# A change to a kernel

A Trainium2 kernel in raw Bass. Each change is traced through the code before it is run; then its result is given, and at the end why.

## The inputs

From the reference program:

~~~python
D_MODEL = 1024
BATCH = 1
SEQ = 256
DEPTH = 1
DEC_BATCH = 8
DEC_SEQ = 4
PAST_LEN = 256
PAGE_SIZE = 128
N_HEADS = 8
HEAD_DIM = D_MODEL // N_HEADS
N_KV_HEADS = 2
GROUP = N_HEADS // N_KV_HEADS
N_IDX_HEADS = 8
IDX_DIM = 64
TOPK_MAX = 256
Q_BLOCK = 128
D_CONV = D_MODEL
CONV_WIDTH = 31
N_SUBKEYS = 128
N_EXPERTS = N_SUBKEYS * N_SUBKEYS
PEER_HEADS = 8
PEER_KEY_DIM = 256
PEER_HALF = PEER_KEY_DIM // 2
PEER_TOPK = 16
PEER_CHUNK = 256
N_ADA = 6
EPS = 1e-6
NEG_INF = -1e30
SPLITS = (N_HEADS * HEAD_DIM, N_KV_HEADS * HEAD_DIM, N_KV_HEADS * HEAD_DIM,
          N_IDX_HEADS * IDX_DIM, IDX_DIM, N_IDX_HEADS, 2 * D_CONV, 2 * D_MODEL)
D_IN = sum(SPLITS)
F32 = jnp.float32
kernel_name = 'dsa_conformer_peer_adaln_decode_step'
~~~

The reference program's inputs, by name, type and shape:

~~~text
x_prompt: float32 [1, 256, 1024]
x_sample: float32 [8, 4, 1024]
cache_k: float32 [20, 128, 2, 128]
cache_v: float32 [20, 128, 2, 128]
cache_idx_k: float32 [20, 128, 64]
state_conv: float32 [8, 30, 1024]
page_table: int32 [8, 2]
c_prompt: float32 [1, 1024]
c_sample: float32 [8, 1024]
w_ada: float32 [1024, 6144]
b_ada: float32 [6144]
g_norm1: float32 [1024]
g_norm2: float32 [1024]
w_in: float32 [1024, 6216]
g_q: float32 [128]
g_k: float32 [128]
w_o_attn: float32 [1024, 1024]
w_dw: float32 [31, 1024]
b_dw: float32 [1024]
ln_g: float32 [1024]
ln_b: float32 [1024]
w_conv_out: float32 [1024, 1024]
w_out: float32 [1024, 1024]
w_q_peer: float32 [1024, 2048]
sub_keys1: float32 [128, 128]
sub_keys2: float32 [128, 128]
u_emb: float32 [16384, 1024]
v_emb: float32 [16384, 1024]
~~~

## The kernel

This version passes the check below. Parts that the changes do not touch are left out, as marked.

~~~python
from contextlib import ExitStack
import numpy as np
import concourse.bass as bass
from concourse import mybir
P = 128
D = 1024
KC = D // P
TP, NSEQ, TD = 256, 8, 4
TS = NSEQ * TD
T = TP + TS
NQ = TP // P
NT = NQ + 1
NG = 1 + NSEQ
# ... lines 14 to 18 left out
PAGE, NPAGES = 128, 2
PAST = PAGE * NPAGES
PROMPT_TOPK = TP // 4
SAMPLE_TOPK = (PAST + TD) // 4
# ... lines 23 to 30 left out
CG = ADA_COLS // P
# ... lines 32 to 36 left out
LINEAR = (CONV + [("ki", 0)] + [("qi", n) for n in range(4)]
          + [("k", n) for n in range(KV)] + [("q", n) for n in range(H)]
          + [("gate_a", n) for n in range(KC)] + [("gate_b", n) for n in range(KC)]
# ... lines 40 to 43 left out
for key in LINEAR:
# ... lines 45 to 48 left out
CW_ADA = 32
def spread(keys, start, each, every=1):
    out, n = [], start
    for i, key in enumerate(keys):
# ... lines 53 to 67 left out
GATE_B = [("gate_b", n) for n in range(KC)]
# ... lines 69 to 71 left out
PLAN = HEAD + GATE_A + GATE_B + MERGE + REST
# ... lines 73 to 76 left out
for key in PLAN:
    if key[0] not in ("v", "turn"):
# ... lines 79 to 101 left out
for key in BANKED:
    if key[0] in ("ki", "qi", "v", "gate_a", "gate_b", "turn", "peer_q"):
        n_evac += 1
        ACT_EVAC[key] = n_evac
    if key[0] in ("k", "q"):
        n_evac += 2
        ACT_EVAC[key] = n_evac
STAGES = [("conv_a", "conv_g", "ki", "qi", "k", "q", "gate_a", "gate_b"), ("conv_out",), ("attn_out",), ("out",), ("peer_q",)]
CUT = [key for key in PLAN if any(key[0] in kinds for kinds in STAGES) and key not in (("conv_a", 0), ("conv_g", 0))]
NHEAD = CUT.index(("gate_a", 0))
KEY_AT = {POS[key]: key for key in CUT}
# ... lines 113 to 118 left out
PAGE_AT = [pos for pos in range(NFIRST * R + R, NRING) if pos - R + 1 not in ADA_AT][2::2][:NSEQ * NPAGES]
ODD = len(CUT) % 2
# ... lines 121 to 123 left out
def build(nc, a):
# ... lines 125 to 127 left out
    with ExitStack() as ctx:
# ... lines 129 to 135 left out
        pages = sb("pages", NSEQ * NPAGES, dt=i32)
# ... lines 137 to 139 left out
        big = sb("big", NBIG)
        with ExitStack() as before_gates:
# ... lines 142 to 146 left out
            ident = sb_early("ident", P)
            ones = sb_early("ones", P)
# ... lines 149 to 190 left out
        cache_k = early.take(NSEQ * NPAGES, KV, PAGE)
        cache_v = early.take(NSEQ * NPAGES, KV * P)
        i_at = early.at
        cache_i = early.take(NSEQ * NPAGES, PAGE)
        wide_at = i_at - 2 * NSEQ * NPAGES * KV * PAGE - KC * T
# ... lines 196 to 199 left out
        cvec = early.take(3, KC)
# ... lines 201 to 209 left out
        alibi_past = rz.take(NPAGES, NSEQ * H * TD)
        alibi_new = rz.take(NSEQ * H * TD)
        own = rz.take(PAST + TS)
        s_relu = rz.take(NPAGES, IH * TS)
# ... lines 214 to 216 left out
        s_iscT = rz.take(NPAGES + 1, TS)
        s_isc = rz.take(PAST + TS)
        s_sel = rz.take(PAST + TS)
# ... lines 220 to 222 left out
        s_stat = rz.take(2, 4)
# ... lines 224 to 226 left out
        s_prT = r1.take(NPAGES + 1, NSEQ * H * TD)
        s_row = r1.take(2, PAST + TS)
# ... lines 229 to 231 left out
        eps = early.take(1)
# ... lines 233 to 237 left out
        warm = isc[:, 0, 0:1]
# ... lines 239 to 244 left out
        ri = Region(big, i_at + NSEQ * NPAGES * PAGE)
# ... lines 246 to 302 left out
        lin, adab, stb, pa = ps[0:NBANK], ps[2], ps[3], ps[4:8]
# ... lines 304 to 391 left out
        idx_used = sem("idx_used")
# ... lines 393 to 395 left out
        y_normed = sem("y_normed")
        conv_ready = sem("conv_ready")
# ... lines 398 to 402 left out
        s_summed = sem("s_summed")
        s_turned = sem("s_turned")
# ... lines 405 to 448 left out
        dve_step = sem("dve_step")
# ... lines 450 to 453 left out
        def _(sp):
# ... lines 455 to 533 left out
        def _(pool):
            pool.dma_start(pages[0:1, :], a["pages"]).then_inc(pages_in, 16)
            nc.gpsimd.memset(cs, 0.0).then_inc(zeroed, 1)
            nc.gpsimd.memset(ones[:, :], 1.0).then_inc(zeroed, 1)
            nc.gpsimd.memset(eps, EPS).then_inc(zeroed, 1)
# ... lines 539 to 542 left out
            def low_tile(n):
                pool.wait_ge(lin_hi, n + 1)
                if n >= 2:
                    pool.wait_ge(tile_done, POS[CUT[n - 2]] + 1)
                nc.gpsimd.tensor_tensor(split[:, n % 2, 1], ring[:, POS[CUT[n]] % R, :], split[:, n % 2, 0].bitcast(f32),
                                        ALU.subtract).then_inc(lin_lo, 1)
            def low_tiles(kinds):
                for n, key in enumerate(CUT):
# ... lines 551 to 558 left out
            for n in range(NHEAD - 2):
# ... lines 560 to 571 left out
            for n in range(NHEAD - 2, NHEAD):
# ... lines 573 to 581 left out
            low_tiles(("gate_b",))
# ... lines 583 to 586 left out
            pool.wait_ge(lin_lo, CUT.index(("attn_out", 0)))
# ... lines 588 to 644 left out
        def _(eng):
# ... lines 646 to 648 left out
            def root(value):
                eng.wait_ge(stats, value)
                nc.scalar.activation(rstd, stb[:, 0:T], ACT.Sqrt, bias=eps, scale=1.0 / D).then_inc(stat_r, 1)
            eng.dma_start(cT, a["cT"]).then_inc(c_in, 16)
            eng.dma_start(x[:, :, :], a["xT"]).then_inc(inputs, 16)
            for dst, src in ((ident[:, :], "ident"), (iota_f, "iota"), (gnorm[:, :, :], "gnorm"), (badaT, "badaT")):
# ... lines 655 to 664 left out
            for dst, src in ((wdw, "wdw"), (cvec, "cvec")):
# ... lines 666 to 680 left out
            def cut_tile(key):
                n, at = CUT.index(key), POS[key]
                eng.wait_ge(tile_loaded[at % R], loaded(at))
                if n >= 2:
                    eng.wait_ge(lin_hi_used, n - 1)
                    eng.wait_ge(lin_lo, n - 1)
                nc.scalar.activation(split[:, n % 2, 0], ring[:, at % R, :], ACT.Copy).then_inc(lin_hi, 1)
            def cut_rhs(parts, src, k, ready, value, n=T):
                eng.wait_ge(ready, value)
                nc.scalar.activation(parts[:, 0, k * T:k * T + n], src[:, k, 0:n], ACT.Copy).then_inc(rhs_hi, 1)
            for k in range(KC):
                cut_rhs(rhs_parts, hT, k, h_ready, 3 * (k + 1))
            nc.scalar.activation(warm, eps, ACT.Sigmoid)
            for key in HEAD:
                kind, m = key[:2]
                if kind not in ("v", "turn", "ada"):
                    at = POS[key] + 1
                    while at in ADA_AT:
                        at += 1
                    if at in KEY_AT:
                        cut_tile(KEY_AT[at])
                if kind == "conv_a":
                    continue
                if kind == "ada":
                    if key[2] == R - 1:
                        group_copy(m)
                elif kind == "turn":
                    turned_copy(m)
                elif kind == "conv_g":
                    eng.wait_ge(tile_done, POS[key] + 1)
                    nc.scalar.activation(sig[:, m], lin[BANK[key]][:, 0:T], ACT.Sigmoid).then_inc(sig_ready, 1)
                    if m in (1, 2):
                        part = slice((m - 1) * KC // 2, m * KC // 2)
                        eng.dma_start(staged_s[:, part], a["stateT"][:, part]).then_inc(conv_in, 16)
                    if m == 3:
                        eng.dma_start(qkg, a["qkg"]).then_inc(conv_in, 16)
                    if m == 4:
                        eng.wait_ge(conv_in, 48)
                        nc.scalar.activation(zs[:, :, :, 0:LEFT], staged_s, ACT.Copy).then_inc(state_in, 1)
                elif kind == "ki":
                    evac(key, ki)
                elif kind == "qi":
                    evac(key, qi[:, m])
                elif kind == "v":
                    eng.wait_ge(v_done, m + 1)
                    rows = tokens(m)[1]
                    nc.scalar.activation(vtok[0:rows, m], lin[BANK[key]][0:rows, 0:VW], ACT.Copy)\
                        .then_inc(act_evac, 1)
                else:
                    n = QK.index(key)
                    evac(key, kT[:, m] if kind == "k" else q[:, m])
                    evac(key, sq_qk[n], ACT.Square)
                    if key == ("q", 3):
                        eng.wait_ge(z_ready, 2 * KC)
                        nc.scalar.activation(staged_s, zs[:, :, :, TD:TD + LEFT], ACT.Copy).then_inc(conv_staged, 1)
                        nc.scalar.activation(staged_p, zp[:, :, TP:TP + LEFT], ACT.Copy).then_inc(conv_staged, 1)
            cut_tile(("gate_a", 1))
            eng.wait_ge(conv_stored, 32)
            eng.wait_ge(qk_sums, 1)
            nc.scalar.activation(qk_rms[0:len(QK)], stb[0:len(QK), 0:T], ACT.Sqrt, bias=eps[0:len(QK)], scale=1.0 / P)\
                .then_inc(qk_root, 1)
            for n in range(NQ * IH):
                if n == 9:
                    square_all(y, y_centred, 1)
                if n == 14:
                    root(3)
                if n % 2 == 0:
                    if n:
                        cut_tile(CUT[NHEAD + n // 2 + 1])
                    evac(("gate_a", n // 2), ga[:, n // 2], ACT.Sigmoid)
                    key = GATE_A[GATE_A.index(("gate_a", n // 2)) + 1]
                    if key[0] == "turn":
                        turned_copy(key[1])
                    if n % (2 * R) == 2 * (R - 1):
                        group_copy(NFIRST + 4 + n // (2 * R))
                keys = P * (n // IH + 1)
                eng.wait_ge(idx_prod, n + 1)
                if n >= 2:
                    eng.wait_ge(idx_used, n - 1)
                nc.scalar.activation(relu[:, n % 2, 0:keys], pa[n % 2][:, 0:keys], ACT.Relu, scale=IDX_SCALE)\
                    .then_inc(idx_relu, 1)
# ... lines 762 to 767 stand in the diff
            eng.wait_ge(conv_stored, 32)
            for par in range(2):
                cols = slice(par * 128, par * 128 + 128)
                nc.scalar.activation(s_relu[:, :, cols], pa[2 + par][:, 0:256].rearrange("p (m b) -> p m b", m=NPAGES),
                                     ACT.Relu, scale=IDX_SCALE).then_inc(s_relued, 1)
                nc.scalar.activation(n_relu[0:TS, cols], pa[2 + par][0:TS, 256:384], ACT.Relu, scale=IDX_SCALE)\
# ... lines 774 to 785 stand in the diff
            cut_rhs(rhs_other, y, KC - 1, conv_ready, KC)
            hi_all = rhs_parts[:, 0].rearrange("p (k t) -> p k t", t=T)
            for n in range(NQ * H + 2):
                if n < NQ * H:
                    keys = P * (n // H + 1)
                    eng.wait_ge(row_max, n + 1)
                    nc.scalar.activation(lg[:, n % 2, 0:keys], lg[:, n % 2, 0:keys], ACT.Exp, bias=stat[:, n, 0:1],
                                         accum_out=stat[:, n, 1:2]).then_inc(exped, 1)
                    eng.wait_ge(inverse, n + 1)
                    nc.scalar.activation(lg[:, n % 2, 0:keys], lg[:, n % 2, 0:keys], ACT.Copy, scale=stat[:, n, 2:3])\
                        .then_inc(normed, 1)
                if n % 2 == 0 and n // 2 < KC:
                    if n:
                        cut_tile(("conv_out", n // 2))
                elif n == NQ * H:
                    cut_tile(("attn_out", 0))
                if 1 <= n <= NQ * H:
                    m = n - 1
                    keys = P * (m // H + 1)
                    eng.wait_ge(turned, m + 1)
                    if m >= 2:
                        eng.wait_ge(mixed, m - 1)
                    nc.scalar.activation(prT[:, m % 2, 0:keys], pa[2][:, 0:keys], ACT.Copy).then_inc(turned_copied, 1)
                if n >= 2:
                    m = n - 2
                    eng.wait_ge(mixed, m + 1)
                    nc.scalar.activation(attn[:, m % H, tokens(m // H)[0]], pa[3][:, 0:P], ACT.Copy)\
                        .then_inc(mixed_copied, 1)
                    if m >= H:
                        cut_rhs(rhs_parts, attn, m - H, mixed_copied, m + 1, TP)
                if n == 13:
                    eng.wait_ge(s_mixed_copied, 4)
                    nc.scalar.activation(hi_all[:, :, TP:T], attn[:, :, TP:T], ACT.Copy).then_inc(s_attn_hi, 1)
                if n == 5:
                    turned_copy(NGRP - 3)
                if n in (2, 4):
                    g = n // 2 - 1
                    eng.wait_ge(s_rowmax, g + 1)
                    eng.wait_ge(rhs_lo, 2 * KC)
                    nc.scalar.activation(s_row[:, g], stb[:, 0:PAST + TS], ACT.Exp, bias=s_stat[:, g, 0:1],
                                         accum_out=s_stat[:, g, 1:2]).then_inc(s_exped, 1)
            eng.wait_ge(tile_done, POS["conv_out", KC - 1] + 1)
            for n in range(1, KC + 2):
                cut_tile(("attn_out", n) if n < KC else ("out", n - KC))
                if n >= 2:
                    cut_rhs(rhs_other, ga, n - 2, merged, n - 1)
            nc.scalar.activation(warm, eps, ACT.Sqrt)
            for k in range(KC):
                if k + 2 < KC:
                    cut_tile(("out", k + 2))
                eng.wait_ge(x1_ready, 3 * k + 3)
                nc.scalar.activation(pa[0][:, 0:T] if k == 0 else y[:, k], x[:, k], ACT.Square).then_inc(squares2, 1)
            eng.wait_ge(x1_ready, 3 * KC)
            eng.dma_start(x_dram, x[:, :, :]).then_inc(x_stored, 16)
            root(4)
            cut_tile(("peer_q", 0))
            eng.wait_ge(tile_done, POS["out", KC - 1] + 1)
            eng.wait_ge(h2_ready, 1)
            nc.scalar.activation(hi_all[:, :, TP:T], h2[:, :, TP:T], ACT.Copy).then_inc(s_rhs_hi, 1)
            for k in range(KC):
                eng.wait_ge(h2_ready, k + 2)
                nc.scalar.activation(hi_all[:, k, 0:TP], h2[:, k, 0:TP], ACT.Identity, bias=mod[:, 3, k, 0:1])\
                    .then_inc(rhs_hi, 1)
            def cut_high(c, n, loaded, first=False):
                eng.wait_ge(tile_loaded[slot_of(n)], loaded)
                if not first:
                    eng.wait_ge(hi_used, c - 1)
                    eng.wait_ge(lo_ready, c - 1)
                nc.scalar.activation(split[:, (n + ODD) % 2, 0], ring[:, slot_of(n), :], ACT.Copy).then_inc(hi_ready, 1)
            def first_of(n):
                return 16 * (loads_before(n) + 1)
            eng.wait_ge(stored, 16 * 4)
            for n in range(2 * PH):
                if n + 1 < 2 * PH:
                    cut_tile(("peer_q", n + 1))
                else:
                    eng.wait_ge(x_stored, 16)
# ... lines 863 to 951 left out
            for i, k in enumerate(SHARED):
                eng.wait_ge(bank_done, k + 1)
                nc.scalar.activation(y_low[:, i], ps[k][:, TP:2 * TP], ACT.Copy, scale=gate2[:, k, 0:1]).then_inc(y_scaled, 1)
# ... lines 955 to 958 left out
        def _(dve):
# ... lines 960 to 986 left out
            for half in range(2):
                ks = slice(half * CG, (half + 1) * CG)
                dve.wait_ge(mod_turned, half + 1)
                scale, shift = (pa[half][:, i * P:(i + 1) * P].rearrange("p (c g) -> p c g", g=CW_ADA)[:, :, 0:NG]
                                for i in range(2))
                for which, turned_cols in ((1, scale), (0, shift)):
                    bias = badaT[:, which * KC + half * CG:which * KC + (half + 1) * CG]
                    step(V.tensor_tensor(mod[:, which, ks], turned_cols, bias.unsqueeze(2).to_broadcast([P, CG, NG]),
# ... lines 995 to 1022 left out
            for slot in range(first_tap(KC - 1) + CW):
# ... lines 1024 to 1026 left out
                for k in range(KC):
# ... lines 1028 to 1031 left out
                    if j == 0:
# ... lines 1033 to 1035 left out
                        ins = V.tensor_scalar(acc, zp[:, k, 0:TP], w, cvec[:, 0, k:k + 1], ALU.mult, ALU.add)
# ... lines 1037 to 1049 left out
            step(V.tensor_copy(windows[:, :, :, CW], cvec[:, 0].unsqueeze(2).to_broadcast([P, KC, NSEQ])))
# ... lines 1051 to 1065 left out
            V.tensor_copy(qk_place[0:len(QK)], ident[0:len(QK), 0:len(QK)]).then_inc(qk_low, 1)
# ... lines 1067 to 1072 left out
            for par in range(2):
                V.tensor_tensor(wi_diag[0:TS, par * 4:par * 4 + 4], wi[:, par].unsqueeze(2).to_broadcast([TS, 4, TS]),
                                ident[0:TS, 0:TS].unsqueeze(1).to_broadcast([TS, 4, TS]), ALU.mult).then_inc(s_wi, 1)
# ... lines 1076 to 1115 left out
            for k in range(KC):
                V.tensor_tensor(y[:, k], y[:, k], rstd, ALU.mult).then_inc(y_normed, 1)
# ... lines 1118 to 1121 left out
            for m in range(NPAGES):
# ... lines 1123 to 1125 left out
            V.tensor_reduce(s_iscT[:, 0:NPAGES], s_relu.rearrange("p m (a b) -> p m b a", b=TS), AX.X, ALU.add)\
                .then_inc(s_summed, 1)
            V.tensor_reduce(s_iscT[0:TS, NPAGES], n_relu[0:TS].rearrange("p (a b) -> p b a", b=TS), AX.X, ALU.add)\
                .then_inc(s_summed, 1)
            dve.wait_ge(s_turned, 1)
            keys = PAST + TS
# ... lines 1132 to 1162 left out
            V.tensor_copy(s_of[0:TS].rearrange("p (b h t) -> p b h t", h=H, t=TD),
                          seq(ident[0:TS, 0:TS]).unsqueeze(2).to_broadcast([TS, NSEQ, H, TD])).then_inc(s_q_ready, 1)
            def merge_conv(n):
                key = ("conv_out", n)
                dve.wait_ge(tile_done, POS[key] + 1)
                dve.wait_ge(act_evac, ACT_EVAC["gate_b", n])
# ... lines 1169 to 1175 left out
            def bias(n):
# ... lines 1177 to 1182 left out
            bias(0)
            for n in range(NQ * H):
# ... lines 1185 to 1193 left out
                if n + 1 < NQ * H:
                    bias(n + 1)
                if n % 2:
                    key = ("conv_out", n // 2)
                    i = CUT.index(key)
                    dve.wait_ge(lin_hi, i + 1)
                    dve.wait_ge(tile_done, POS[CUT[i - 2]] + 1)
# ... lines 1201 to 1212 left out
                if n in (1, 3):
                    g = n // 2
                    dve.wait_ge(s_rows, g + 1)
                    V.tensor_reduce(s_stat[:, g, 0:1], stb[:, 0:PAST + TS], AX.X, ALU.max, negate=True).then_inc(s_rowmax, 1)
                if n == 5:
                    for g in range(2):
                        dve.wait_ge(s_exped, g + 1)
                        step(V.reciprocal(s_stat[:, g, 2:3], s_stat[:, g, 1:2]))
                        settle()
                        V.tensor_scalar(s_row[:, g], s_row[:, g], s_stat[:, g, 2:3], None, ALU.mult).then_inc(s_normed, 1)
                if n == 6:
                    dve.wait_ge(s_back, 1)
                    V.tensor_copy(s_prT[:, 0:NPAGES], stb[:, :].rearrange("p (m r) -> p m r", m=NPAGES))\
                        .then_inc(s_back_copied, 1)
                if n == 8:
                    dve.wait_ge(s_back, 2)
                    V.tensor_copy(s_prT[0:TS, NPAGES], stb[0:TS, 0:256]).then_inc(s_back_copied, 1)
# ... lines 1230 to 1384 left out
            step(V.tensor_reduce(fold[:, :], ident[:, :].rearrange("p (g t) -> p t g", t=TS), AX.X, ALU.add))
# ... lines 1386 to 1469 left out
                        weights(g2, (i + 1) // R, (i + 1) % R)
                    elif not last:
                        weights(g2 + 1, 0, 0)
                    value_low(c, n, *((u_done, NSUB) if first and i < 2 else (o_done, c - 1)))
                    if slot is not None:
                        add_row(sparse * NROW + slot, slot)
            SPARSE, TURNS = 3, TS // NROW
            v_turns(0, first=True)
            with dve.Fori(1, SPARSE) as g2:
                v_turns(g2)
            dve.wait_ge(row_zero, 1)
            v_turns(SPARSE, sparse=0)
            with dve.Fori(SPARSE + 1, SPARSE + TURNS) as g2:
                v_turns(g2, sparse=g2 - SPARSE)
            v_turns(SPARSE + TURNS, sparse=TURNS, adds=ADDS[:TS % NROW])
            with dve.Fori(SPARSE + TURNS + 1, NSUB // (2 * R) - 1) as g2:
                v_turns(g2)
            v_turns(NSUB // (2 * R) - 1, last=True)
            dve.wait_ge(x_loaded, 16)
            def first_half(k):
                dve.wait_ge(bank_done, k + 1)
                V.scalar_tensor_tensor(ye[:, k, 0:TP], ps[k][:, 0:TP], gate2[:, k, 0:1], xe[:, k, 0:TP], ALU.mult, ALU.add)\
                    .then_inc(y_half, 1)
            def second_half(k):
                dve.wait_ge(y_half, k + 1)
                V.scalar_tensor_tensor(ye[:, k, 0:TP], ps[k][:, TP:2 * TP], gate2[:, k, 0:1], ye[:, k, 0:TP], ALU.mult,
                                       ALU.add).then_inc(y_out, 1)
            first_half(0)
            second_half(0)
            for k in SHARED:
                dve.wait_ge(y_scaled, SHARED.index(k) + 1)
                first_half(k)
                first_half(k + 1)
                if k + 2 == KC - 1:
                    first_half(KC - 1)
                second_half(k + 1)
            second_half(KC - 1)
        @block.tensor
        def _(pe):
            MM = nc.tensor.matmul
            def sums(src, *last_src):
                every = (src, *last_src)
                for n, part in enumerate(every):
                    last = MM(stb[:, 0:T], ones[:, :], part, start=(n == 0), stop=(n == len(every) - 1))
                last.then_inc(stats, 1)
            def bank_of(key):
                if key[0] != "conv_a":
                    free(BANKED.index(key))
                    return lin[BANK[key]]
                if key[1] >= 3:
                    pe.wait_ge(z_ready, 2 * (key[1] - 3) + 2)
                return pa[key[1] % 3]
            def linear(key, rhs, chunk_ready=None):
                bank = bank_of(key)
                pe.wait_ge(tile_loaded[POS[key] % R], loaded(POS[key]))
                w = ring[:, POS[key] % R, :].rearrange("p (k m) -> p k m", m=P)
                for k in range(KC):
                    if chunk_ready is not None:
                        pe.wait_ge(chunk_ready, 3 * k + 3)
                    last = MM(bank[:, 0:T], w[:, k], rhs[:, k], start=(k == 0), stop=(k == KC - 1))
                last.then_inc(tile_done, 1)
            def free(n):
                if n < NBANK:
                    return
                kind, m = key = BANKED[n - NBANK]
                if kind == "conv_g":
                    pe.wait_ge(sig_ready, m + 1)
                elif kind == "conv_out":
                    pe.wait_ge(gated, m + 1)
                elif kind == "attn_out":
                    pe.wait_ge(merged, m + 1)
                elif kind == "out":
                    pe.wait_ge(x1_ready, 3 * m + 3)
                else:
                    pe.wait_ge(act_evac, ACT_EVAC[key])
            h_hi, h_lo = (rhs_parts[:, part].rearrange("p (k t) -> p k t", t=T) for part in range(2))
            g_hi, g_lo = (rhs_other[:, part].rearrange("p (k t) -> p k t", t=T) for part in range(2))
# ... lines 1547 to 1553 stand in the diff
                rhs_h, rhs_l = (g_hi, g_lo) if stage % 2 else (h_hi, h_lo)
                hi, lo = (split[:, n % 2, part].rearrange("p (k m) -> p k m", m=P) for part in range(2))
                out = (bank_of(key) if halves in ((), (0,)) else lin[BANK[key]])[:, 0:T]
                for half in halves or range(2):
                    if half == 0:
                        pe.wait_ge(lin_hi, n + 1)
                        if key == ("peer_q", 0):
                            pe.wait_ge(s_rhs_hi, 1)
                        if key == ("attn_out", 0):
                            pe.wait_ge(s_attn_hi, 1)
                        for k in range(KC):
                            if first:
                                pe.wait_ge(rhs_hi, stage * KC + k + 1)
                            MM(out, hi[:, k], rhs_h[:, k], start=(k == 0), stop=False)
                            if key == ("peer_q", 0):
                                keep_busy(1)
                    if key == ("peer_q", 0) and half == 0:
                        pe.wait_ge(s_rhs_lo, 1)
                    if key == ("attn_out", 0) and half == 0:
                        pe.wait_ge(s_attn_lo, 1)
                    for k in range(half * KC // 2, (half + 1) * KC // 2):
                        if first:
                            pe.wait_ge(rhs_lo, stage * KC + k + 1)
                        last = MM(out, hi[:, k], rhs_l[:, k], start=False, stop=False)
# ... lines 1578 to 1583 stand in the diff
                last.then_inc(tile_done, 1)
            def ada_tile(g, s, bank):
                pos = POS["ada", g, s]
                if pos < NWIDE:
                    pe.wait_ge(wide_loaded[pos], 16)
                    w = wide_tiles[:, pos]
                else:
                    pe.wait_ge(tile_loaded[pos % R], loaded(pos))
                    w = ring[:, pos % R, :]
                w = w.rearrange("p (j c m) -> p j c m", j=2, m=P)
                for j in range(2):
                    k = 2 * s + j
                    for c in range(CG):
                        last = MM(bank[c * CW_ADA:(c + 1) * CW_ADA, 0:P], cs[:, k], w[:, j, c], start=(k == 0),
                                  stop=(k == KC - 1))
                last.then_inc(tile_done, 1)
            def late_ada(i, s, j):
                if j == 0:
                    pe.wait_ge(late_loaded[i * R + s], 32)
                w = late_tiles[:, i * R + s].rearrange("p (j c m) -> p j c m", j=2, m=P)
                k = 2 * s + j
                for c in range(CG):
                    last = MM(pa[1 + i][c * CW_ADA:(c + 1) * CW_ADA, 0:P], cs[:, k], w[:, j, c], start=(k == 0),
                              stop=(k == KC - 1))
                if k == KC - 1:
                    last.then_inc(late_done, 1)
            def later_ada(key):
                kind, g, s = key
                if s == 0 and g > NFIRST:
                    pe.wait_ge(ada_copied, g)
                ada_tile(g, s, adab)
            def turn_group(g):
                key = ("turn", g)
                free(BANKED.index(key))
                pe.wait_ge(ada_copied, g + 1)
                nc.tensor.transpose(lin[BANK[key]][:, 0:P], m_row2[:, g % 2], ident[:, :]).then_inc(group_turned, 1)
            pe.wait_ge(zeroed, 6)
            pe.wait_ge(c_silu, 1)
            for i, g in enumerate(FIRST):
                if i >= 2:
# ... lines 1624 to 1629 stand in the diff
                if i % 2 == 1:
                    half = i // 2
                    pe.wait_ge(consts, 64)
                    pe.wait_ge(ada_copied, i + 1)
                    for j in range(2):
                        last = nc.tensor.transpose(pa[half][:, j * P:(j + 1) * P], m_row[:, 2 * half + j], ident[:, :])
                    last.then_inc(mod_turned, 1)
            def qk_sum(n):
                pe.wait_ge(act_evac, ACT_EVAC[QK[n]])
                if n == 0:
                    pe.wait_ge(stat_r, 1)
                last = MM(stb[0:len(QK), 0:T], pick_head[:, len(QK) - 1 - n:2 * len(QK) - 1 - n], sq_qk[n],
                          start=(n == 0), stop=(n == len(QK) - 1))
                if n == len(QK) - 1:
                    last.then_inc(qk_sums, 1)
            for key in HEAD:
                if key[0] == "ada":
                    later_ada(key)
                elif key[0] == "turn":
                    turn_group(key[1])
                elif key[0] == "v":
                    n = BANKED.index(key)
                    free(n)
                    pe.wait_ge(vw_in, 32)
                    cols, rows = tokens(key[1])
                    for k in range(KC):
                        last = MM(lin[n % NBANK][0:rows, 0:VW], hT[:, k, cols], v_w[:, k], start=(k == 0),
                                  stop=(k == KC - 1))
                    last.then_inc(v_done, 1)
                elif key not in CUT:
                    linear(key, hT, h_ready if key == ("conv_a", 0) else None)
                else:
                    linear_cut(key)
                    if key in QK[1:]:
                        qk_sum(QK.index(key) - 1)
            pe.wait_ge(z_ready, 2 * KC)
            gate_a = iter(GATE_A)
            for n in range(NQ * IH):
                if n % 2 == 0:
                    linear_cut(next(gate_a))
                    key = next(gate_a)
                    if key[0] == "turn":
                        turn_group(key[1])
                        key = next(gate_a)
                    later_ada(key)
                if n == 0:
                    qk_sum(len(QK) - 1)
                if n == 6:
                    pe.wait_ge(chunk_sums, 2)
                    pe.wait_ge(prompt_sum, KC - 1)
                    pe.wait_ge(qk_root, 1)
                    sums(over_y)
                if n % 2 == 0:
                    for j in range(2):
                        t, h = divmod(n + j, IH)
                        half = slice(ID * j, ID * j + ID)
                        if n >= 2:
                            pe.wait_ge(idx_relu, n + j - 1)
                        MM(pa[j][:, 0:P * (t + 1)], qi[half, h // 2, tokens(t)[0]], ki[half, 0:P * (t + 1)],
                           start=True, stop=True).then_inc(idx_prod, 1)
                if QK_AT <= n < QK_AT + len(QK):
                    m = n - QK_AT
                    pe.wait_ge(qk_low, 2)
                    if m >= 2:
                        pe.wait_ge(qk_ready, m - 1)
                    place = qk_place[0:len(QK), m:m + 1].to_broadcast([len(QK), P])
                    for part in range(2):
                        last = MM(pa[2 + m % 2][:, 0:T], place, qk_parts[0:len(QK), part], start=(part == 0), stop=(part == 1))
                    last.then_inc(qk_spread, 1)
                if n == 13:
                    pe.wait_ge(chunk_sums, 3)
                    sums(over_yy)
            pe.wait_ge(qk_ready, len(QK))
            pe.wait_ge(cache_in, 16 * 4 * NSEQ * NPAGES)
            for m in range(NPAGES):
                for b in range(NSEQ):
                    for par in range(2):
                        half = slice(ID * par, ID * par + ID)
                        out = pa[2 + par][:, m * 128:m * 128 + 128]\
                            .rearrange("p (pair s) -> p pair s", s=TS)[:, :, b * TD:b * TD + TD]
                        MM(out, cache_i[half, b * NPAGES + m], qi[half, :, TP + b * TD:TP + b * TD + TD],
                           start=True, stop=True)
            for par in range(2):
                half = slice(ID * par, ID * par + ID)
                last = MM(pa[2 + par][0:TS, 256:384].rearrange("p (a b) -> p a b", b=TS),
                          ki[half, TP:T], qi[half, :, TP:T], start=True, stop=True)
            last.then_inc(s_idx_prod, 1)
            pe.wait_ge(s_wi, 2)
# ... lines 1718 to 1731 stand in the diff
                if n < NQ * H:
                    t, h = divmod(n, H)
                    if n >= 2:
                        pe.wait_ge(biased, n - 1)
                    MM(pa[n % 2][:, 0:P * (t + 1)], q[:, h, tokens(t)[0]], kT[:, h // HG, 0:P * (t + 1)],
                       start=True, stop=True).then_inc(logits, 1)
                if n >= 2:
                    m, half = divmod(n - 2, 2)
                    linear_cut(("conv_out", m), half)
                if n == 3:
                    turn_group(NGRP - 3)
                if 1 <= n <= NQ * H:
                    m = n - 1
                    pe.wait_ge(normed, m + 1)
                    if m >= 1:
                        pe.wait_ge(turned_copied, m)
                    for blk in range(m // H + 1):
                        last = nc.tensor.transpose(pa[2][:, blk * P:(blk + 1) * P],
                                                   lg[:, m % 2, blk * P:(blk + 1) * P], ident[:, :])
                    last.then_inc(turned, 1)
                if n >= 2:
                    m = n - 2
                    t, h = divmod(m, H)
                    pe.wait_ge(turned_copied, m + 1)
                    if m >= 1:
                        pe.wait_ge(mixed_copied, m)
                    kv = h // HG
                    for blk in range(t + 1):
                        last = MM(pa[3][:, 0:P], vtok[:, blk, kv * P:(kv + 1) * P], prT[:, m % 2, blk * P:(blk + 1) * P],
                                  start=(blk == 0), stop=(blk == t))
                    last.then_inc(mixed, 1)
                if n in (0, 3):
                    g = n // 2
                    rows = slice(g * P, (g + 1) * P)
                    if g == 0:
                        pe.wait_ge(s_sel_ready, 1)
                        pe.wait_ge(s_q_ready, KV + 1)
                        pe.wait_ge(attn_in, 48)
                        pe.wait_ge(stat_r, 2)
                    else:
                        pe.wait_ge(s_exped, g)
                    MM(stb[:, 0:PAST + TS], s_of[0:TS, rows], s_sel[0:TS], start=True, stop=False)
                    for m in range(NPAGES):
                        MM(stb[:, m * P:(m + 1) * P], alibi_past[:, m, rows], ident[:, :], start=False, stop=False)
                    MM(stb[:, PAST:PAST + TS], alibi_new[0:TS, rows], ident[0:TS, 0:TS], start=False, stop=False)
                    for kv in range(KV):
                        for m in range(NPAGES + 1):
                            for i in range(4):
                                b = 4 * g + i
                                keys = cache_k[:, b * NPAGES + m, kv] if m < NPAGES else kT[:, kv, TP:T]
                                at = slice(m * P, (m + 1) * P) if m < NPAGES else slice(PAST, PAST + TS)
                                last = MM(stb[i * TS:(i + 1) * TS, at], s_q[:, kv, b], keys, start=False,
                                          stop=(kv == KV - 1 and m == NPAGES))
                    last.then_inc(s_rows, 1)
                if n == 6:
                    pe.wait_ge(s_normed, 2)
                    for g in range(2):
                        for m in range(NPAGES):
                            last = nc.tensor.transpose(stb[:, m * 256 + g * P:m * 256 + (g + 1) * P],
                                                       s_row[:, g, m * P:(m + 1) * P], ident[:, :])
                    last.then_inc(s_back, 1)
                if n == 8:
                    pe.wait_ge(s_back_copied, 1)
                    for g in range(2):
                        last = nc.tensor.transpose(stb[0:TS, g * P:(g + 1) * P], s_row[:, g, PAST:PAST + TS],
                                                   ident[:, :])
                    last.then_inc(s_back, 1)
                if n == 10:
                    pe.wait_ge(s_back_copied, 2)
                    for g in range(2):
                        for m in range(NPAGES + 1):
                            for i in range(4):
                                b = 4 * g + i
                                out = stb[i * TS:(i + 1) * TS, g * KV * P:(g + 1) * KV * P]
                                if m < NPAGES:
                                    MM(out, s_prT[:, m, b * TS:(b + 1) * TS], cache_v[:, b * NPAGES + m, :],
                                       start=(m == 0), stop=False)
                                else:
                                    last = MM(out, s_prT[0:TS, NPAGES, b * TS:(b + 1) * TS], vtok[0:TS, NQ, 0:KV * P],
                                              start=False, stop=True)
                    last.then_inc(s_mixed, 1)
                if n == 12:
                    pe.wait_ge(s_out_copied, 1)
                    for g in range(2):
                        for kv in range(KV):
                            last = nc.tensor.transpose(stb[:, (g * KV + kv) * P:(g * KV + kv + 1) * P],
                                                       s_out[:, g, kv * P:(kv + 1) * P], ident[:, :])
                    last.then_inc(s_out_turned, 1)
            for n in range(KC):
                linear_cut(("attn_out", n))
            for n in range(KC):
                linear_cut(("out", n))
# ... lines 1824 to 1834 left out
            for n in range(2 * PH):
                linear_cut(("peer_q", n))
                if n == 1:
                    pe.wait_ge(late_copied, 2)
                    for i in range(2):
                        last = nc.tensor.transpose(pa[3][:, i * P:(i + 1) * P], m_row2[:, i], ident[:, :])
                    last.then_inc(late_turned, 1)
                if n % 4 == 3:
                    pe.wait_ge(act_evac, ACT_EVAC["peer_q", n])
                    for t in range(NQ):
# ... lines 1845 to 1848 left out
                        for j in range(4):
                            last = MM(pa[m % 4][:, j * P:(j + 1) * P], qh[:, n - 3 + j, cols], sk[:, j % 2],
                                      start=True, stop=True)
                        last.then_inc(pscore, 1)
                    for j in range(4):
                        q4 = (n - 3 + j) // 2 % 4
                        last = MM((adab, stb)[n // 8][q4 * TS:(q4 + 1) * TS, j % 2 * NSUB:(j % 2 + 1) * NSUB],
# ... lines 1856 to 1860 left out
            def scores(c, n, first=False, gates=None):
# ... lines 1862 to 1866 left out
                for k in range(KC):
                    MM(out, u_hi[:, k], h_hi[:, k], start=(k == 0), stop=False)
                    last = MM(out, u_hi[:, k], h_lo[:, k], start=False, stop=False)
# ... lines 1870 to 1873 left out
                for k in range(KC):
                    last = MM(out, u_lo[:, k], h_hi[:, k], start=False, stop=(k == KC - 1))
# ... lines 1876 to 1884 left out
            for n in range(3):
                for t in range(NQ):
                    cols = tokens(t)[0]
                    last = nc.tensor.transpose(pa[n][:, cols], tsel[:, t, n], ident[:, :])
# ... lines 1889 to 1891 left out
            def gate_tokens(q, n, pair, first=False):
# ... lines 1893 to 1895 left out
                for j in range(2):
                    s = 2 * pair + j
                    last = MM(ps[2 + 2 * (n % 2) + pair][:, j * 2 * P:(j + 1) * 2 * P], hot2[:, s],
# ... lines 1899 to 1908 left out
            def outputs(c, n, first=False, last=False):
# ... lines 1910 to 1912 left out
                def high(k):
                    return MM(ps[k][:, 0:2 * TP], v[0][:, k], w_both, start=first, stop=last)
                def lower(k):
                    return MM(ps[k][:, 0:TP], v[1][:, k], w[:, 0], start=False, stop=False)
# ... lines 1917 to 1935 left out
            def samples():
                pe.wait_ge(row_summed, TS)
                pe.wait_ge(y_out, 1)
                for k in range(KC):
                    ins = MM(ps[0][:, k * TS:(k + 1) * TS], s_sum[:, k * P:(k + 1) * P], fold[:, :], start=True, stop=True)
# ... lines 1941 to 1949 left out
def constants():
# ... lines 1951 to 1955 left out
    key = np.arange(NPAGES)[None, :] * P + p[:, None]
    past = -slope[:, None] * (PAST + t4 - key[:, :, None, None])
    past = np.broadcast_to(past[:, :, None], (P, NPAGES, NSEQ, H, TD))
# ... lines 1959 to 1961 left out
    own = np.zeros((TS, PAST + TS))
    same = (ts[:, None] // TD == ts // TD) & (ts <= ts[:, None])
    own[:, PAST:] = np.where(same, 0.0, NEG)
    made = {
        "ident": np.eye(P), "iota": np.broadcast_to(p, (P, P)), "dist": dist,
        "causal": np.where(dist >= 0, 0.0, NEG), "alibi_past": past.reshape(P, NPAGES, -1),
# ... lines 1968 to 1970 left out
def layouts(v):
# ... lines 1972 to 1979 left out
    tiles = {"conv_a": cut(w_conv[:, :D]), "conv_g": cut(w_conv[:, D:]), "ki": cut(np.concatenate([w_ki, w_ki], 1)),
             "qi": cut(w_qi), "k": cut(w_k), "q": cut(w_q), "gate_a": cut(w_gate[:, :D]), "gate_b": cut(w_gate[:, D:]),
# ... lines 1982 to 1986 left out
    for key, n in TILE.items():
# ... lines 1988 to 1997 left out
    made = {
# ... lines 1999 to 2003 left out
        "cvec": chunks(np.stack([v["b_dw"], v["ln_g"], v["ln_b"]])).transpose(0, 2, 1),
# ... lines 2005 to 2033 left out
~~~

## The check

Each version is built for the chip and then run in the instruction-level simulator with its race detector on. The run must end, and the outputs must be finite and agree with the reference within bounds. A version can fail by a data race, a semaphore race, a deadlock, NaN or inf, wrong values, a read of memory that it has not written, or a refusal by the build. The simulator fills memory that was never written with NaN and refuses most reads of bytes that still belong to an earlier tile.

## Change 1, to the kernel above

~~~diff
--- before.py
+++ after.py
@@ -762,6 +762,13 @@
                 if n == 1:
                     eng.wait_ge(qk_rstd, 1)
                     nc.scalar.activation(qk_parts[0:len(QK), 0], qk_rms[0:len(QK)], ACT.Copy).then_inc(qk_high, 1)
+            def silu(k):
+                eng.wait_ge(y_normed, k + 1)
+                nc.scalar.activation(y[:, k], y[:, k], ACT.Silu, bias=cvec[:, 2, k:k + 1], scale=cvec[:, 1, k:k + 1])\
+                    .then_inc(conv_ready, 1)
+            nc.scalar.activation(s_stat[:, 0, 2:3], eps, ACT.Silu)
+            for k in range(2):
+                silu(k)
             eng.wait_ge(s_idx_prod, 1)
             eng.wait_ge(y_prompt, KC)
             eng.wait_ge(y_sample, 1)
@@ -774,12 +781,12 @@
                     .then_inc(s_relued, 1)
             eng.wait_ge(qk_ready, KV)
             for n in range(KC):
-                cut_tile(CUT[NHEAD + KC + n + 1])
+                if n != 1:
+                    cut_tile(CUT[NHEAD + KC + n + 1])
                 if n == 0:
-                    for k in range(KC):
-                        eng.wait_ge(y_normed, k + 1)
-                        nc.scalar.activation(y[:, k], y[:, k], ACT.Silu, bias=cvec[:, 2, k:k + 1],
-                                             scale=cvec[:, 1, k:k + 1]).then_inc(conv_ready, 1)
+                    for k in range(2, KC):
+                        silu(k)
+                    cut_tile(CUT[NHEAD + KC + 2])
                 evac(("gate_b", n), gb[:, n], ACT.Sigmoid)
                 if n:
                     cut_rhs(rhs_other, y, n - 1, conv_ready, n)
@@ -1547,7 +1554,7 @@
             def keep_busy(n):
                 for _ in range(n):
                     MM(pa[3][:, 0:T], g_lo[:, 0, 0:P], g_lo[:, 0], start=True, stop=True)
-            def linear_cut(key, *halves):
+            def linear_cut(key, *halves, between=None):
                 n = CUT.index(key)
                 stage, = (i for i, kinds in enumerate(STAGES) if key[0] in kinds)
                 first = n == 0 or CUT[n - 1][0] not in STAGES[stage]
@@ -1578,6 +1585,8 @@
                 last.then_inc(lin_hi_used, 1) if 1 in (halves or range(2)) else None
                 if halves == (0,):
                     return
+                if between:
+                    between()
                 pe.wait_ge(lin_lo, n + 1)
                 for k in range(KC):
                     last = MM(out, lo[:, k], rhs_h[:, k], start=False, stop=(k == KC - 1))
@@ -1624,6 +1633,9 @@
                     pe.wait_ge(ada_copied, i - 1)
                 for s in range(R):
                     ada_tile(g, s, lin[i % 2])
+                    if 4 * i + s >= 9:
+                        for _ in range(2):
+                            MM(pa[3][:, 0:P], ones[:, :], ones[:, :], start=True, stop=True)
                 if i == 0:
                     pe.wait_ge(chunk_sums, 1)
                     sums(over_x)
@@ -1718,14 +1730,14 @@
             pe.wait_ge(idx_relu, NQ * IH)
             MM(pa[0][:, 0:IH * TS], ones[0:TS, :], wi_diag[0:TS].rearrange("p a b -> p (a b)"), start=True, stop=True)\
                 .then_inc(s_wi_prod, 1)
+            def turn_scores():
+                pe.wait_ge(s_summed, 2)
+                for m in range(NPAGES):
+                    nc.tensor.transpose(pa[1][0:TS, m * P:(m + 1) * P], s_iscT[:, m], ident[:, :])
+                nc.tensor.transpose(pa[1][0:TS, PAST:PAST + TS], s_iscT[0:TS, NPAGES], ident[0:TS, 0:TS])\
+                    .then_inc(s_turned, 1)
             for n in range(KC):
-                linear_cut(("gate_b", n))
-                if n == 0:
-                    pe.wait_ge(s_summed, 2)
-                    for m in range(NPAGES):
-                        nc.tensor.transpose(pa[1][0:TS, m * P:(m + 1) * P], s_iscT[:, m], ident[:, :])
-                    nc.tensor.transpose(pa[1][0:TS, PAST:PAST + TS], s_iscT[0:TS, NPAGES], ident[0:TS, 0:TS])\
-                        .then_inc(s_turned, 1)
+                linear_cut(("gate_b", n), between=None if n else turn_scores)
             pe.wait_ge(qk_ready, len(QK))
             pe.wait_ge(s_relued, 4)
             for n in range(NQ * H + 2):
~~~

### Trace

1. The hunks in order.
   - ACT, after the 16-trip index loop: new `silu(k)`, a dummy `activation(s_stat[:, 0, 2:3], eps, ACT.Silu)`, then silu(0) and silu(1), all before `eng.wait_ge(s_idx_prod, 1)`. Touches y, cvec, s_stat, y_normed, conv_ready.
   - ACT gate_b loop: silu for k = 2..7 only; the cut of `CUT[NHEAD + KC + 2]` moves from n = 1 to n = 0, before the evac of gate_b 0. Touches split, lin_hi.
   - PE `linear_cut`: new keyword `between`, called after the lin_hi_used increment and before the lin_lo wait.
   - PE first ada groups: from `4 * i + s >= 9`, two extra matmuls of ones by ones into `pa[3][:, 0:P]`.
   - PE gate_b loop: the turning of s_iscT into pa[1] becomes `turn_scores`, run inside gate_b 0 instead of after it.

2. silu(0), silu(1): are the operands final that early? Each waits `y_normed >= k + 1`, incremented by DVE at `V.tensor_tensor(y[:, k], y[:, k], rstd, ALU.mult).then_inc(y_normed, 1)`, one per k in order. rstd comes from `root(3)` at n = 14 of the ACT index loop, already issued. PE's sums of `over_y` and `over_yy` precede stats = 3, so the readers of y that feed them are finished. The bias and scale operands are the removed ones. conv_ready still rises in the order k = 0..7, so `cut_rhs(rhs_other, y, n - 1, conv_ready, n)` with n = 1 finds y[:, 0] done.

3. Can waiting for y_normed before s_relued close a cycle? In DVE order the y_normed loop stands at 1116, and the reduces of s_relu come afterwards (1126). The lines between 1076 and 1115 are left out; the printed needs of y_normed are stat_r from root(3), hence stats = 3, which PE issues at n == 13 of its index loop. PE reaches that with idx_relu and gate_a work that ACT has already issued. Nothing printed there needs s_relued or s_idx_prod, so ACT passes.

4. The dummy write. s_stat is `rz.take(2, 4)`, in the same region as s_relu. s_relu's first write follows waits on y_prompt, y_sample and conv_stored, which suggests that rz lies over the convolution's inputs. Does the dummy, which stands before these waits, overwrite bytes still being read? The base of rz is left out, so the worst case is taken.
   - conv_stored >= 32 was waited already, before the qk_rms activation ahead of the index loop.
   - ACT passed `square_all(y, y_centred, 1)` at n = 9 and `root(3)` at n = 14. stats = 3 needs chunk_sums 3 and PE's earlier sums over y, which waited `chunk_sums 2` and `prompt_sum KC - 1`. A centred y needs the mean over all T columns, prompt and sample, so the taps that read the inputs came before it.
   The order therefore reaches ACT by another path than the two later waits. It closes subject to the unseen base of rz.

5. Later users of that same column: DVE writes `s_stat[:, g, 2:3]` by reciprocal at n == 5, after `s_exped >= g + 1`, which ACT raises much later in its in-order queue. The multiply then reads the reciprocal. No reader sees the dummy's value. The input eps is finite, memset by Pool, and read again afterwards. The Trainium skill (ScalarE: Activation LUTs) gives a table switch a cost, not a change of result, so the early Silu only moves the load.

6. The moved cut. Let g be the index of gate_b 0, g = NHEAD + 8. In the index loop n = 14 cuts `CUT[NHEAD + 8]`, gate_b 0. Now n = 0 cuts g+1, runs silu 2..7, cuts g+2 and evacuates gate_b 0; n = 1 cuts nothing; n = 2 cuts g+3; n = 7 cuts g+8, the tile after the gates. Each tile is cut once, in order, so the lin_hi counts hold.

7. Does cutting g+2 before the evac of gate_b 0 deadlock? `cut_tile` waits lin_hi_used >= g+1 and lin_lo >= g+1, that is, the high half of gate_b 0 consumed by PE and its low half made by Pool. PE's high half needs lin_hi g+1 (cut at n = 14) and a free bank, owed to keys evacuated in the index loop. The increment of lin_hi_used stands before `between()`, so it does not wait for turn_scores. Pool's `low_tile(g)` waits tile_done of tile g-2, gate_a 6, finished. The ring slot of gate_b 2 was last held four positions earlier, a tile before gate_b 0; SP's load lines are left out. No printed wait here needs gate_b 0's evac.

8. Does that cut overwrite live data? split slot (g+2) % 2 is gate_b 0's. Its high part is read by PE's two high passes (closed by lin_hi_used) and by Pool's subtract (closed by lin_lo). PE's low pass reads `split[:, n % 2, 1]`, which ACT does not write; Pool rewrites it only after `tile_done` of CUT[n-2]. This closes.

9. turn_scores inside gate_b 0: tile_done of gate_b 0 now depends on s_summed = 2. DVE raises that from s_relu and n_relu, which ACT writes before its gate_b loop, and from wi_diag's product (s_wi_prod), which PE issues just above. ACT needs tile_done of gate_b 0 only at its evac, later. DVE goes from y_normed to the reduces with lines 1118-1121 and 1123-1125 left out; their inputs are those two products. No cycle appears.

10. PSUM in that hook: the transposes write pa[1], whose index-product readers finished by `idx_relu, NQ * IH`. gate_b 0's open accumulation sits in a lin bank, ps[0:NBANK], so the transposes' clearing of bits stays in another bank; the Trainium skill (PSUM) gives the zero region as the bank holding the output. `start=False` low matmuls still add to the right partial. DVE reads pa[1] after s_turned, as before. The conv_out calls with halves pass no `between`.

11. Warm matmuls: with R = 4, i = 2 gives s = 1..3, i = 3 gives s = 0..3, two each. ones is [128, 128], memset by Pool under zeroed, and PE passed `zeroed >= 6`. `sums` already uses ones as a stationary operand; here it is also moving, with equal dtype. Output is 128 columns in one bank.

12. Who else holds pa[3] then? mod_turned transposes use pa[0] and pa[1]; conv_a uses `pa[key[1] % 3]`; sums use stb; ada groups use lin[i % 2]. The first printed user of pa[3] is the qk spread (`pa[2 + m % 2]`), a later PE write with start=True. The Trainium skill (TensorE) states that matmuls complete in program order, so the spread's write lands after the warm ones. No other engine is printed touching ps[7] that early; ACT's x squares are in left-out lines.

13. Weighing: no printed line shows a fault. The riskiest access is the dummy write into s_stat before the y_prompt and y_sample waits; root(3), behind a centred y, and the earlier conv_stored wait order it. The next risk is the early cut of gate_b 2, closed by lin_hi_used standing before `between()`. The remaining doubt is a race on unseen aliases of rz or on pa[3]. A pass is forecast.

Verdict before the run: it passes the check (chance of passing: 82 in 100).

### Result

The version passed the check.

## Why change 1 passed

A near version failed with a data race:

~~~text
RaceCondition: Single-core race (core 0)
READ(big) without proper synchronization with prior op WRITE(big) which is Activation instruction #144, but this READ is only synchronized with Activation instructions through #143.
Prior Instruction I-2090 : ACT Activation out=[dt.float32@big_set+35550:[[36864, 128], [1, 1]]] in=[dt.float32@big_set+35226:[[36864, 128], [1, 1]], 0, 1, 0] func=ActivationFunctionType.Silu 
[cut]
~~~

From that version to this one:

~~~diff
--- before.py
+++ after.py
@@ -767,5 +767,5 @@
                 nc.scalar.activation(y[:, k], y[:, k], ACT.Silu, bias=cvec[:, 2, k:k + 1], scale=cvec[:, 1, k:k + 1])\
                     .then_inc(conv_ready, 1)
-            nc.scalar.activation(warm, eps, ACT.Silu)
+            nc.scalar.activation(s_stat[:, 0, 2:3], eps, ACT.Silu)
             for k in range(2):
                 silu(k)
~~~

The place that could most easily have broken is the early table warm-up, a real write that needs a dead target. Here it is `nc.scalar.activation(s_stat[:, 0, 2:3], eps, ACT.Silu)`. That column's next printed access is DVE's reciprocal at `n == 5`. It follows `dve.wait_ge(s_exped, g + 1)`, which ACT raises after the dummy in its own queue. The reciprocal overwrites the value before the multiply reads it.

The near version wrote `warm`, and `warm = isc[:, 0, 0:1]`. Its run names Activation #144, I-2090, func Silu, one element per partition, as a write that a later READ(big) is not ordered after; the read is synchronized only through #143. Only the dummy's target differs. The reader is cut from the message; likely it is DVE reading the prompt's index scores, whose lines are left out.

The other two printed `warm` writes stand elsewhere: Sigmoid before the HEAD loop, ahead of the index products, and Sqrt after `tile_done` of the last conv_out, behind the prompt attention. The new place, right after the index loop, likely falls between filling and use of the scores; the lines that fill and read `isc` are left out.

The deciding rule is in the message: a read must be synchronized with the prior write to its bytes. The code supplies that through `s_exped`.

On a chip. No chip run of this version is shown, and a pass in the simulator leaves that open.

The trace in hindsight. The forecast was right. Step 5 decided it: it follows the dummy's own column to its next writer and finds that no reader sees the value. Step 13 ranked the same write as riskiest, though for earlier users of the region rather than for a live target.

The recount agrees: the moved cut is g+2 with `lin_hi_used` and `lin_lo` at g+1, and R = 4 follows from `k = 2 * s + j` over KC = 8.

Step 4 rested on the unseen base of rz, steps 3 and 9 on left-out DVE lines, step 7 on the unseen loads, step 12 on ACT's left-out squares. The pass settles these doubts for the simulator only.

To carry over. When a dummy activation is moved or added to load a table early, find what its output aliases and check that the column is dead at that point and rewritten, behind a wait, before its next read.
